# A change to a kernel

A Trainium2 kernel in raw Bass. Each change is traced through the code before it is run; then its result is given, and at the end why.

## The inputs

From the reference program:

~~~python
D_MODEL = 1024
BATCH = 1
SEQ = 512
DEPTH = 1
DEC_BATCH = 8
DEC_SEQ = 4
PAST_LEN = 4096
PAGE_SIZE = 128
PLE_DIM = 256
POOL_WIDTH = D_MODEL // 2
POOL_WINDOWS = (2, 4, 8, 16)
POOL_GROUPS = len(POOL_WINDOWS)
POOL_GROUP_DIM = POOL_WIDTH // POOL_GROUPS
POOL_STATE = max(POOL_WINDOWS) - 1
RWKV_WIDTH = D_MODEL // 2
RWKV_HEAD_DIM = 64
RWKV_HEADS = RWKV_WIDTH // RWKV_HEAD_DIM
DECAY_LORA = 64
AAA_LORA = 64
GATE_LORA = 128
SHIFT_WIDTH = 3 * RWKV_WIDTH + DECAY_LORA + AAA_LORA + GATE_LORA
SHIFT_SPLITS = (RWKV_WIDTH, 2 * RWKV_WIDTH, 3 * RWKV_WIDTH,
                3 * RWKV_WIDTH + DECAY_LORA, 3 * RWKV_WIDTH + DECAY_LORA + AAA_LORA)
IN_WIDTH = POOL_WIDTH + SHIFT_WIDTH + 2 * D_MODEL
N_GROUPS = 4
EXPERTS_PER_GROUP = 8
N_EXPERTS = N_GROUPS * EXPERTS_PER_GROUP
TOP_K_IN_GROUP = 2
D_EXPERT = 256
RMS_EPS = 1e-6
GN_EPS = 64e-5
kernel_name = "pool_rwkv7_hier_moe_ple_decode_step"
~~~

The reference program's inputs, by name, type and shape:

~~~text
x_prompt: float32 [1, 512, 1024]
x_sample: float32 [8, 4, 1024]
state_pool: float32 [1, 8, 15, 512]
state_shift: float32 [1, 8, 1792]
state_wkv: float32 [1, 8, 8, 64, 64]
p_prompt: float32 [1, 1, 512, 256]
p_sample: float32 [1, 8, 4, 256]
norm_mix: float32 [1, 1024]
w_in: float32 [1, 1024, 4352]
pool_mix: float32 [1, 4, 128, 128]
pool_scale: float32 [1, 512]
w_branch_a: float32 [1, 512, 1024]
shift_mu: float32 [1, 1792]
decay_w0: float32 [1, 512]
decay_w2: float32 [1, 64, 512]
iclr_a0: float32 [1, 512]
iclr_a2: float32 [1, 64, 512]
gate_g2: float32 [1, 128, 512]
k_k: float32 [1, 512]
k_a: float32 [1, 512]
r_k: float32 [1, 8, 64]
ln_x_w: float32 [1, 512]
ln_x_b: float32 [1, 512]
w_branch_b: float32 [1, 512, 1024]
w_out: float32 [1, 1024, 1024]
norm_ffn: float32 [1, 1024]
w_route_group: float32 [1, 1024, 4]
b_route_group: float32 [1, 4]
w_route_expert: float32 [1, 1024, 32]
b_route_expert: float32 [1, 32]
expert_gate: float32 [1, 32, 1024, 256]
expert_up: float32 [1, 32, 1024, 256]
expert_down: float32 [1, 32, 256, 1024]
norm_ple: float32 [1, 1024]
w_ple_gate: float32 [1, 1024, 1024]
w_ple_proj: float32 [1, 256, 1024]
norm_final: float32 [1024]
~~~

## The kernel

This version passes the check below. Parts that the changes do not touch are left out, as marked.

~~~python
import concourse.bass as bass
from concourse import mybir
from contextlib import ExitStack
import numpy as np
import math
F32 = mybir.dt.float32
ALU = mybir.AluOpType
ACT = mybir.ActivationFunctionType
AX = mybir.AxisListType
P = 128
D = 1024
KD = D // P
NPR, NB, TS = 512, 8, 4
NSM = NB * TS
T = NPR + NSM
HT = T // 2
H, HD = 8, 64
J = H // 2
C = NPR // HD
L = 64
NTILE = 5
ROWS = [P, P, P, P, NSM]
ZB = 14
DECAY = math.exp(-0.5)
GN_EPS = 64e-5
RMS_EPS = 1e-6
def const_layout():
    at, out = 0, {}
    for name, n in (("ident", 128), ("pair", 128), ("pairmean", 128), ("gmask", 128), ("gmask_s", 64),
                    ("bmask", 8), ("mt_s", 32), ("m_s", 32), ("up32", 32), ("inv", 64), ("eps", 1), ("seg", T)):
        out[name] = (at, n)
        at += n
    return out, at
CONST, NCONST = const_layout()
def make_consts():
    c = np.zeros((P, NCONST), np.float32)
    def put(name, a):
        at, n = CONST[name]
        c[:a.shape[0], at:at + n] = a
    p = np.arange(P)
    put("ident", np.eye(P))
    pair = (p[:, None] // 64 == p[None, :] // 64).astype(np.float32)
    put("pair", pair)
    put("pairmean", pair / 64)
    s = np.arange(64)
    strict = (s[:, None] < s[None, :]).astype(np.float32)
    incl = (s[:, None] <= s[None, :]).astype(np.float32)
    put("gmask", np.tile(np.concatenate([strict, incl], 1), (2, 1)))
    q = np.arange(32)
    same = q[:, None] // 4 == q[None, :] // 4
    ss, si = same & (q[:, None] < q[None, :]), same & (q[:, None] <= q[None, :])
    put("gmask_s", np.tile(np.concatenate([ss, si], 1).astype(np.float32), (2, 1)))
    put("bmask", np.tile((q[:, None] // 4 == np.arange(8)[None, :]).astype(np.float32), (2, 1)))
    put("mt_s", ss.astype(np.float32))
    put("m_s", ss.T.astype(np.float32))
    up = (q[:, None] < q[None, :]).astype(np.float32)
    put("up32", np.tile(up, (2, 1)))
    inv = np.stack([1.0 / np.minimum(np.arange(16) + 1, 2 << g) for g in range(4)])
    put("inv", np.tile(inv.reshape(1, 64), (P, 1)))
# ... lines 60 to 63 left out
    put("seg", np.tile(seg[None], (P, 1)))
    return c
def mixer(nc, a, o, ctx, BIG, PB, PQ, bank, kept):
    def sb(name, shape, dt=F32):
        return ctx.enter_context(nc.sbuf_tensor(name, shape, dt))
    def sem(name):
        return nc.alloc_semaphore(name=name)
    W8 = 4 * T
    slot = lambda i, n=W8: BIG[:, i * W8:i * W8 + n]
    R, K, V, SG, A, CS, KQ, NR = [slot(i).rearrange("p (j t) -> p j t", j=J) for i in range(8)]
    xt = BIG[:, 5 * W8:5 * W8 + NTILE * D].rearrange("p (n d) -> p n d", n=NTILE)
    CW = C * 128 + 64
    ARBK = sb("ARBK", [P, 2 * J * CW])
    AR = ARBK[:, 0:J * CW].rearrange("p (j x) -> p j x", j=J)
    BK = ARBK[:, J * CW:2 * J * CW].rearrange("p (j x) -> p j x", j=J)
    hT = sb("hT", [P, KD, T])
    NU = 5
# ... lines 81 to 96 left out
    rows = sb("rows", [46, P])
    vec = sb("vec", [P, 46])
    omka = sb("omka", [P, J])
    gmix = sb("gmix", [P, KD])
# ... lines 101 to 109 left out
    GL = sb("GL", [P, J, C + NB])
    c_ = lambda name: cst[:, CONST[name][0]:CONST[name][0] + CONST[name][1]]
    ident, pair, pairmean = c_("ident"), c_("pair"), c_("pairmean")
    MU, W0, A0, KKW, KAW, RKW, LNW, LNB, PSC = 0, 14, 18, 22, 26, 30, 34, 38, 42
    def view(i, off, n, parts=P):
        return BIG[0:parts, i * W8 + off:i * W8 + off + n]
# ... lines 116 to 118 left out
    MT = view(5, 0, 1024).rearrange("p (s t) -> p s t", s=32)
# ... lines 120 to 122 left out
    XA = view(7, 0, C * H * 32, 32).rearrange("p (n t) -> p n t", t=32)
    XT = BIG[0:64, 5 * W8:5 * W8 + C * H * 64].rearrange("p (n t) -> p n t", t=64)
    P2T = view(1, 0, C * H * 32, 64).rearrange("p (n t) -> p n t", t=32)
    ARZ = [view(0, 1024 * k, 1024).rearrange("p (j q x t) -> p j q x t", j=J, q=2, x=2) for k in range(2)]
    Gs = [view(1, 1024 * k, 1024).rearrange("p (h x) -> p h x", h=H) for k in range(2)]
    BKt = [view(3, 512 * k, 512) for k in range(2)]
    SAV = [view(3, 1024 + 512 * k, 512) for k in range(2)]
    RHS = view(7, 0, 512, 64)
    S0z = view(7, 512, 512).rearrange("p (j q v) -> p j q v", j=J, q=2)
    Stmp = view(7, 1024, 256).rearrange("p (j v) -> p j v", j=J)
    SoT = twa[0:64, 0:512]
    OT = pooled
    LATE = KD - 5
    plan = []
    plan += [("z", 12, "a"), ("z", 13, "a")]
    plan += [("z", 4 + j, "a") for j in range(J)]
    plan += [("lw", j, "a") for j in range(J)] + [("la", j, "a") for j in range(J)]
    plan += [("z", j, "a") for j in range(J)]
    plan += [("nrm", j, "a") for j in range(J)]
    plan += [("z", 8 + j, "a") for j in range(J)]
    plan += [("u", g, "a") for g in range(J)]
    plan += [("ga", 0, "a"), ("ga", 1, "a")]
    plan += [("mix", g, "v") for g in range(J)]
    plan += [("ba", 0, "v"), ("ba", 1, "v")]
    for m in range(2, LATE):
        plan += [("ga", m, "a"), ("ba", m, "v")]
    plan += [("bon", j, "v") for j in range(J)]
    N0 = len(plan)
    for m in range(LATE, KD):
        plan += [("ga", m, "a"), ("ba", m, "v")]
    N1 = len(plan)
    plan += [("gb", m, "a") for m in range(4)]
    plan += [("mean", j, "v") for j in range(J)] + [("gb", 4, "a")] + [("var", j, "a") for j in range(J)]
    plan += [("gb", m, "a") for m in range(5, KD)]
    plan += [("g2", j, "v") for j in range(J)]
    plan += [("bb", m, "v") for m in range(KD)]
    index = {(k, i): n for n, (k, i, _) in enumerate(plan)}
    taken = lambda n: sum(1 for q in plan[:n + 1] if q[2] == plan[n][2])
    units = []
    for kind, i, _ in plan:
        if kind == "z":
            units.append(("in", 4 + i))
        if kind == "u":
            units.append(("in", i))
        if kind == "ga":
            units.append(("in", 18 + i))
        if kind == "gb":
            units.append(("in", 26 + i))
        if kind == "ba" and i % 2 == 0:
            units.append(("ba", i))
        if kind == "bb" and i % 2 == 0:
            units.append(("bb", i))
    unit_no = {u: n for n, u in enumerate(units)}
    def unit_of(kind, i):
        if kind in ("z", "u", "ga", "gb"):
            return unit_no[("in", {"z": 4, "u": 0, "ga": 18, "gb": 26}[kind] + i)]
        if kind in ("ba", "bb"):
            return unit_no[(kind, i - i % 2)]
        return None
    last_use = {}
    for n, (kind, i, _) in enumerate(plan):
        if unit_of(kind, i) is not None:
            last_use[unit_of(kind, i)] = n
    s_const = sem("s_const"); s_rows = sem("s_rows"); s_x = [sem(f"s_x{n}") for n in range(NTILE)]
    s_gmix = sem("s_gmix"); s_shin = sem("s_shin"); s_plin = sem("s_plin"); s_lora = sem("s_lora"); s_mixw = sem("s_mixw")
# ... lines 188 to 192 left out
    s_big = sem("s_big"); s_act_took = sem("s_act_took"); s_dve_took = sem("s_dve_took")
# ... lines 194 to 204 left out
    mmd = nc.dram_tensor("mmd", (128, 32, 32), F32, kind="Internal").ap()
    xtd = nc.dram_tensor("xtd", (128, 32, 32), F32, kind="Internal").ap()
    xnd = nc.dram_tensor("xnd", (128, 32, 32), F32, kind="Internal").ap()
# ... lines 208 to 217 left out
    def took(eng, n):
        eng.wait_ge(s_act_took if plan[n][2] == "a" else s_dve_took, taken(n))
    S0S = BIG[:, 0:NB * J * 128].rearrange("p (b j q v) -> p b j q v", b=NB, j=J, q=2)
    arB = view(3, 0, W8).rearrange("p (j y) -> p j y", j=J)
    SL = BIG[0:64, 5 * W8:5 * W8 + NB * 512]
# ... lines 223 to 236 left out
    WOUT = BIG[0:64, 0:NB * 512].rearrange("p (b x) -> p b x", b=NB)
    SF = view(7, 1792, 256).rearrange("p (j v) -> p j v", j=J)
    SB = BIG[:, 2 * W8:4 * W8].rearrange("p (m t) -> p m t", m=KD)
    SQ = [zx[:, 0, 0:T], zx[:, 1, 0:T], sga[:, 0, :], sga[:, 1, :]]
    WO = ARBK[:, 0:KD * D].rearrange("p (k m) -> p k m", k=KD)
# ... lines 242 to 246 left out
    HN = BIG[:, 0:NTILE * D].rearrange("p (n d) -> p n d", n=NTILE)
    WT_N = 1 + NB
# ... lines 249 to 305 left out
    def _(pool):
        done = [0]
        def link(ins):
            done[0] += 1
            ins.then_inc(s_p, 1)
            pool.wait_ge(s_p, done[0])
# ... lines 312 to 321 left out
        for g in range(J):
# ... lines 323 to 334 left out
            while step < w:
# ... lines 336 to 341 left out
                step, k = 2 * step, 1 - k
            pool.tensor_scalar(pooled[:, g, 16:NPR], curp[:, 31:15 + NPR], 1.0 / w, None, ALU.mult)
            pool.tensor_tensor(pooled[:, g, 0:16], curp[:, 15:31], inv[:, g, :], ALU.mult)
            link(pool.tensor_scalar(pooled[:, g, NPR:T].rearrange("p (b t) -> p b t", b=NB), curs[:, :, 15:19],
                                    1.0 / w, None, ALU.mult))
            pool.tensor_tensor(pooled[:, g, :], pooled[:, g, :], ux[:, 15:15 + T], ALU.subtract).then_inc(s_pooled, 1)
            pool.wait_ge(s_pooled, g + 1)
        def split_heads(c):
            for q in range(2):
                part = slice(64 * q, 64 * q + 64)
                ins = pool.tensor_copy(ARZ[c % 2][part, :, q, :, :].rearrange("p j x t -> p j (x t)"), AR[part, :, c * 128:(c + 1) * 128])
                if q == 0:
                    link(ins)
            ins.then_inc(s_arz, 1)
            pool.wait_ge(s_arz, c + 1)
# ... lines 357 to 418 left out
    def _(act):
# ... lines 420 to 428 left out
        def square_k(j):
            act.wait_ge(s_zm, zpos[4 + j] + 1)
            nc.scalar.activation(NR[:, j, :], K[:, j, :], ACT.Square, scale=vec[:, KKW + j:KKW + j + 1]).then_inc(s_nsq, 1)
        for n, (kind, i, eng) in enumerate(plan):
            if eng != "a":
                continue
            if n == N1:
                break
            if kind == "z":
# ... lines 438 to 446 left out
            if kind in ("lw", "la"):
# ... lines 448 to 451 left out
                dst, b = (SG, W0) if kind == "lw" else (A, A0)
                nc.scalar.activation(half(dst[:, i, :]), big(n), ACT.Sigmoid, bias=vec[:, b + i:b + i + 1]).then_inc(s_act_took, 1)
            if kind == "nrm":
                act.wait_ge(s_big, n + 1)
# ... lines 456 to 482 left out
        def take_turned(c):
            act.wait_ge(s_bt, c + 1)
            if c >= 2:
                act.wait_ge(s_st, c - 1)
            nc.scalar.activation(BKt[c % 2], bank[6], ACT.Copy).then_inc(s_btc, 1)
            act.wait_ge(s_vt, c + 1)
            if c >= 2:
                act.wait_ge(s_o, c - 1)
            nc.scalar.activation(SAV[c % 2][0:64], bank[7][0:64, :], ACT.Copy).then_inc(s_vtc, 1)
        take_turned(0)
        for c in range(C):
            if c + 1 < C:
                take_turned(c + 1)
            act.wait_ge(s_sa, c + 1)
            nc.scalar.activation(SAV[c % 2][64:128], bank[1][64:128, :], ACT.Copy).then_inc(s_sac, 1)
            act.wait_ge(s_o, c + 1)
            nc.scalar.activation(OT[:, :, c * L:(c + 1) * L], bank[3][:, 0:256].rearrange("p (j t) -> p j t", j=J), ACT.Copy).then_inc(s_oc, 1)
        act.wait_ge(s_wT, 1)
        nc.scalar.activation(SoT, bank[6][0:64, :], ACT.Copy).then_inc(s_wTc, 1)
        act.wait_ge(s_vts, 1)
        nc.scalar.activation(SAVs[0:32], bank[3][0:32, :], ACT.Copy).then_inc(s_vtsc, 1)
        act.wait_ge(s_bts, 1)
        nc.scalar.activation(BKtS, bank[2][0:64, :], ACT.Copy).then_inc(s_btsc, 1)
        def take_gate(n):
            act.wait_ge(s_big, n + 1)
            nc.scalar.activation(half(SB[:, plan[n][1], :]), big(n), ACT.Sigmoid).then_inc(s_act_took, 1)
        take_gate(N1)
        act.wait_ge(s_rs, 1)
        nc.scalar.activation(RHSs, bank[0][0:32, :], ACT.Copy).then_inc(s_rsc, 1)
        act.wait_ge(s_sas, 1)
        nc.scalar.activation(SAVs[32:64], bank[1][32:64, :], ACT.Copy).then_inc(s_sasc, 1)
        act.wait_ge(s_os, 1)
        nc.scalar.activation(OsS[32:64], bank[0][32:64, :], ACT.Copy).then_inc(s_osc, 1)
        act.wait_ge(s_osT, 1)
        nc.scalar.activation(OT[:, :, NPR:T], bank[4][:, 0:128].rearrange("p (j t) -> p j t", j=J), ACT.Copy).then_inc(s_oc, 1)
        take_gate(N1 + 1)
        take_gate(N1 + 2)
        act.wait_ge(s_sn, 2 * J)
        for b in range(NB):
            act.wait_ge(s_wT, 2 + b)
            nc.scalar.activation(WOUT[:, b, :], bank[4 + b % 2][0:64, :], ACT.Copy).then_inc(s_wTc, 1)
        for n in range(N1 + 3, len(plan)):
            kind, i, eng = plan[n]
            if eng != "a":
                continue
            if kind == "gb":
                take_gate(n)
            if kind == "var":
                if i == 0:
                    for j in range(J):
                        act.wait_ge(s_dve_took, taken(index["mean", j]))
                        nc.scalar.activation(SQ[j], OT[:, j, :], ACT.Square).then_inc(s_sqo, 1)
                act.wait_ge(s_big, n + 1)
                nc.scalar.activation(half(SQ[i]), big(n), ACT.Sqrt, bias=c_("eps")).then_inc(s_act_took, 1)
        act.wait_ge(s_wout, 32)
        for n in range(NTILE):
            r = ROWS[n]
            act.wait_ge(s_new, 2 * n + 2)
            nc.scalar.activation(HN[0:r, n, :], x0[0:r, n, :], ACT.Square, accum_out=ss[0:r, n:n + 1]).then_inc(s_sqx, 1)
            act.wait_ge(s_msx, n + 1)
            nc.scalar.activation(ss[0:r, n:n + 1], ss[0:r, n:n + 1], ACT.Sqrt).then_inc(s_rtx, 1)
    @block.vector
    def _(dve):
        v = nc.vector
        done = [0]
        def link(ins):
            done[0] += 1
            ins.then_inc(s_v, 1)
            dve.wait_ge(s_v, done[0])
        link(v.memset(ss[:, :], 1.0))
        dve.wait_ge(s_sq, NTILE)
        v.tensor_scalar(ss[:, :], ss[:, :], 1.0 / D, RMS_EPS, ALU.mult, ALU.add).then_inc(s_ms, 1)
        dve.wait_ge(s_rt, 1)
        link(v.reciprocal(ss[:, :], ss[:, :]))
        for n in range(NTILE):
            v.tensor_scalar(xt[0:ROWS[n], n, :], xt[0:ROWS[n], n, :], ss[0:ROWS[n], n:n + 1], None, ALU.mult).then_inc(s_xn, 1)
        dve.wait_ge(s_vecT, 1)
        v.tensor_copy(vec[:, :], bank[4][:, 0:46]).then_inc(s_vec, 1)
        dve.wait_ge(s_vec, 1)
        link(v.tensor_scalar(omka[:, :], vec[:, KAW:KAW + J], -1.0, 1.0, ALU.mult, ALU.add))
        dve.wait_ge(s_gmix, 16)
        for g in range(2 * NTILE):
# ... lines 565 to 575 left out
        def lerp(i):
            k = zpos[i]
            n = index["z", i]
            z = zx[:, k % 2, :]
            dst = {0: R, 1: K, 2: V}[i // 4][:, i % 4, :] if i < 12 else (twa[:, :] if i == 12 else sgd[:, :])
            dve.wait_ge(s_act_took, taken(n))
            v.tensor_copy(sh[:, :, i:i + 1], z[:, NPR:NPR + 33:4].unsqueeze(2)).then_inc(s_sh, 1)
            link(v.tensor_tensor(dz[:, :], z[:, 0:T], z[:, 1:1 + T], ALU.subtract))
            link(v.tensor_tensor(dz[:, NPR:T:TS], stT[:, i, :], z[:, NPR + 1:1 + T:TS], ALU.subtract))
            v.scalar_tensor_tensor(dst, dz[:, :], vec[:, MU + i:MU + i + 1], z[:, 1:1 + T], ALU.mult, ALU.add).then_inc(s_zm, 1)
            dve.wait_ge(s_zm, k + 1)
        flat = lambda x: x.rearrange("p j t -> p (j t)")
# ... lines 588 to 598 left out
        for j in range(J):
            last = v.tensor_scalar(KQ[:, j, :], K[:, j, :], vec[:, KKW + j:KKW + j + 1], None, ALU.mult)
        dve.wait_ge(s_act_took, taken(index["nrm", 3]))
        link(v.tensor_scalar(flat(NR), flat(NR), 1e-12, None, ALU.max))
        link(v.reciprocal(flat(NR), flat(NR)))
        v.scalar_tensor_tensor(flat(KQ), flat(KQ), -1.0, flat(NR), ALU.mult, ALU.mult).then_inc(s_cs, 1)
# ... lines 605 to 607 left out
        def take_mix(g):
            n = index["mix", g]
            dve.wait_ge(s_big, n + 1)
            v.tensor_scalar(half(pooled[:, g, :]), big(n), vec[:, PSC + g:PSC + g + 1], None, ALU.mult).then_inc(s_dve_took, 1)
        def take_ba(m):
            n = index["ba", m]
            dve.wait_ge(s_act_took, taken(index["ga", m]))
            dve.wait_ge(s_big, n + 1)
            v.tensor_tensor(half(merged[:, m, :]), big(n), half(sga[:, m % 2, :]), ALU.mult).then_inc(s_dve_took, 1)
# ... lines 617 to 633 left out
        for j in range(J):
            last = v.tensor_scalar(A[:, j, :], A[:, j, :], vec[:, KAW + j:KAW + j + 1], omka[:, j:j + 1], ALU.mult, ALU.add)
        link(last)
        link(v.tensor_tensor(flat(K), flat(K), flat(A), ALU.mult))
# ... lines 638 to 644 left out
        for j in range(J):
            v.scalar_tensor_tensor(KQ[:, j, :], R[:, j, :], vec[:, RKW + j:RKW + j + 1], K[:, j, :], ALU.mult, ALU.mult).then_inc(s_rkk, 1)
        for j in range(J):
            n = index["bon", j]
# ... lines 649 to 659 left out
        BETWEEN = (8, 18, 25, 29)
# ... lines 661 to 669 left out
        def take_gram(c):
            for r in range(2):
                dve.wait_ge(s_gg, 2 * c + r + 1)
                if c == 0 and r == 0:
                    dve.wait_ge(s_xo, 4)
                if c >= 2:
                    dve.wait_ge(s_o, c - 1)
                v.tensor_tensor(Gs[c % 2][:, 4 * r:4 * r + 4, :], bank[4 + r].rearrange("p (h x) -> p h x", h=4), gm, ALU.mult).then_inc(s_gc, 1)
# ... lines 678 to 693 left out
        dve.wait_ge(s_sz, 1)
        for r in range(4):
            dve.wait_ge(s_slT, r + 1)
            s = bank[4 + r % 2].rearrange("p (b j v) -> p b j v", b=2, j=J)
            for q in range(2):
                for b in range(2):
                    last = v.tensor_copy(S0S[64 * q:64 * q + 64, 2 * r + b, :, q, :], s[64 * q:64 * q + 64, b])
            last.then_inc(s_s0s, 1)
        dve.wait_ge(s_gs, 1)
        v.tensor_tensor(GsS, bank[6][0:64, :].rearrange("p (h x) -> p h x", h=H), c_("gmask_s")[0:64].unsqueeze(1).to_broadcast([64, H, 64]), ALU.mult).then_inc(s_gsc, 1)
        dve.wait_ge(s_ms_, 1)
        wide = lambda x: x.rearrange("p (h t) -> p h t", h=H)
        v.tensor_tensor(wide(MTs), wide(bank[7][0:32, 0:256]), c_("mt_s")[0:32].unsqueeze(1).to_broadcast([32, H, 32]), ALU.mult)
        link(v.tensor_tensor(wide(Ms), wide(bank[7][0:32, 256:512]), c_("m_s")[0:32].unsqueeze(1).to_broadcast([32, H, 32]), ALU.mult))
        dve.wait_ge(s_wTc, 1)
        link(v.tensor_tensor(wide(Xs), wide(MTs), ident[0:32, 0:32].unsqueeze(1).to_broadcast([32, H, 32]), ALU.add))
        dve.wait_ge(s_v, done[0])
        v.tensor_copy(GL[:, 0:1, 0:1], GL[:, 0:1, 0:1]).then_inc(s_msc, 1)
        dve.wait_ge(s_m2, 1)
        link(v.tensor_copy(M2s, bank[4][0:32, 0:256]))
        v.tensor_tensor(Xs, Xs, M2s, ALU.add).then_inc(s_m2c, 1)
        dve.wait_ge(s_m2c, 1)
        dve.wait_ge(s_m3, 1)
        v.tensor_tensor(Xs, Xs, bank[5][0:32, 0:256], ALU.add).then_inc(s_xs, 1)
        for h in range(H):
            j, q = h // 2, h % 2
            dve.wait_ge(s_sts, h + 1)
            sn = Sn[64 * q:64 * q + 64, j]
            link(v.tensor_tensor(sn, bank[6 + j % 2][64 * q:64 * q + 64, :].rearrange("p (b v) -> p b v", b=NB), S0S[64 * q:64 * q + 64, :, j, q, :], ALU.add))
            v.tensor_tensor(sn, sn, GL[64 * q:64 * q + 64, j, C:C + NB].unsqueeze(2).to_broadcast([64, NB, 64]), ALU.mult).then_inc(s_sn, 1)
        for j in range(J):
            n = index["mean", j]
            dve.wait_ge(s_big, n + 1)
            v.tensor_tensor(half(OT[:, j, :]), half(OT[:, j, :]), big(n), ALU.subtract).then_inc(s_dve_took, 1)
        for j in range(J):
            dve.wait_ge(s_act_took, taken(index["var", j]))
            link(v.reciprocal(SQ[j], SQ[j]))
            link(v.tensor_tensor(OT[:, j, :], OT[:, j, :], SQ[j], ALU.mult))
            link(v.tensor_scalar(OT[:, j, :], OT[:, j, :], vec[:, LNW + j:LNW + j + 1], vec[:, LNB + j:LNB + j + 1], ALU.mult, ALU.add))
            link(v.tensor_tensor(OT[:, j, :], OT[:, j, :], A[:, j, :], ALU.add))
            n = index["g2", j]
            dve.wait_ge(s_big, n + 1)
            v.tensor_tensor(half(OT[:, j, :]), half(OT[:, j, :]), big(n), ALU.mult).then_inc(s_yb, 1)
            dve.wait_ge(s_yb, j + 1)
            v.tensor_copy(GL[:, 0:1, 0:1], GL[:, 0:1, 0:1]).then_inc(s_dve_took, 1)
        for m in range(KD):
            n = index["bb", m]
            dve.wait_ge(s_act_took, taken(index["gb", m]))
            dve.wait_ge(s_big, n + 1)
            v.tensor_tensor(half(SB[:, m, :]), half(SB[:, m, :]), big(n), ALU.mult).then_inc(s_dve_took, 1)
            dve.wait_ge(s_dve_took, taken(n))
            v.tensor_tensor(merged[:, m, :], merged[:, m, :], SB[:, m, :], ALU.add).then_inc(s_gn, 1)
        def norm_tile(n):
            r = ROWS[n]
            dve.wait_ge(s_sqx, n + 1)
            v.tensor_scalar(ss[0:r, n:n + 1], ss[0:r, n:n + 1], 1.0 / D, RMS_EPS, ALU.mult, ALU.add).then_inc(s_msx, 1)
            dve.wait_ge(s_rtx, n + 1)
            link(v.reciprocal(ss[0:r, n:n + 1], ss[0:r, n:n + 1]))
            v.tensor_scalar(HN[0:r, n, :], x0[0:r, n, :], ss[0:r, n:n + 1], None, ALU.mult)
        dve.wait_ge(s_res, 16 * NTILE)
        for g in range(2 * NTILE):
            n, q = g // 2, g % 2
            dve.wait_ge(s_xo2, g + 1)
            x = x0[0:ROWS[n], n, 512 * q:512 * q + 512]
            v.tensor_tensor(x, x, bank[4 + g % 4][0:ROWS[n], :], ALU.add).then_inc(s_new, 1)
            if q and n:
                norm_tile(n - 1)
        norm_tile(NTILE - 1)
    @block.tensor
    def _(pe):
        pe.wait_ge(s_const, 16)
# ... lines 765 to 779 left out
        pe.wait_ge(s_hT, 2 * NTILE)
        def group(n):
            kind, i, _ = plan[n]
            if n >= 2:
                took(pe, n - 2)
            u = unit_of(kind, i)
            if u is not None:
                pe.wait_ge(s_unit[u % NU], 16 * (u // NU + 1))
            if kind in ("z", "u", "ga", "gb"):
                wt = ring[:, u % NU, :].rearrange("p (k m) -> p k m", k=KD)
                ops = [(wt[:, k, :], hT[:, k, :]) for k in range(KD)]
            if kind in ("ba", "bb"):
                wt = ring[:, u % NU, :].rearrange("p (k m) -> p k m", k=4)
                rhs = pooled if kind == "ba" else OT
                if (kind, i) == ("ba", 0):
                    pe.wait_ge(s_dve_took, taken(index["mix", 3]))
                if (kind, i) == ("bb", 0):
                    pe.wait_ge(s_yb, J)
                ops = [(wt[:, k, (i % 2) * P:(i % 2) * P + P], rhs[:, k, :]) for k in range(J)]
            if kind in ("lw", "la"):
                pe.wait_ge(s_twa, 1)
                pe.wait_ge(s_zero, 4)
                pe.wait_ge(s_lora, 48)
                ops = [((w2z if kind == "lw" else a2z)[:, i * P:(i + 1) * P], twa[:, :])]
            if kind == "nrm":
                pe.wait_ge(s_nsq, i + 1)
                ops = [(pair, NR[:, i, :])]
            if kind == "mix":
                pe.wait_ge(s_mixw, 16)
                pe.wait_ge(s_pooled, i + 1)
                ops = [(mixw[:, i, :], pooled[:, i, :])]
            if kind == "bon":
                pe.wait_ge(s_rkk, i + 1)
                ops = [(pair, KQ[:, i, :])]
            if kind == "mean":
                pe.wait_ge(s_oc, C + 1)
                ops = [(pairmean, OT[:, i, :])]
            if kind == "var":
                pe.wait_ge(s_sqo, i + 1)
                ops = [(pairmean, SQ[i])]
            if kind == "g2":
                ops = [(g2w[:, i * P:(i + 1) * P], sgd[:, :])]
            for h in range(2):
                for k, (w, x) in enumerate(ops):
                    last = pe.matmul(PB[n % 2][:, h, 0:HT], w, x[:, h * HT:(h + 1) * HT], start=(k == 0), stop=(k == len(ops) - 1))
            last.then_inc(s_big, 1)
        for n in range(N0):
            if plan[n][:2] == ("lw", 0):
# ... lines 828 to 831 left out
                last.then_inc(s_plTp, 1)
            group(n)
            if plan[n][:2] == ("mix", 3):
                pe.wait_ge(s_sh, ZB)
# ... lines 836 to 845 left out
        for c in range(C):
# ... lines 847 to 851 left out
            last.then_inc(s_g1, 1)
        for n in range(N0, N1):
            group(n)
        pe.wait_ge(s_xld, 48)
        pe.wait_ge(s_az0, 2)
# ... lines 857 to 895 left out
        prepare(0)
        took(pe, N1 - 1)
        took(pe, N1 - 2)
        def from_values(c):
            k = c % 2
            pe.wait_ge(s_gc, 2 * c + 2)
            pe.wait_ge(s_vtc, c + 1)
            if c:
                pe.wait_ge(s_rhsc, c)
            for h in range(H):
                pe.matmul(bank[0][0:64, h * 64:h * 64 + 64], Gs[k][0:64, h, 0:64], SAV[k][0:64, h * 64:h * 64 + 64],
                          start=(h == 0), stop=False, skip_group_check=True)
# ... lines 908 to 952 left out
        last.then_inc(s_bts, 1)
        group(N1)
        pe.wait_ge(s_sl, 16)
        pe.wait_ge(s_gc, 2 * C)
# ... lines 957 to 972 left out
            last = pe.matmul(bank[7][0:32, 256 + h * 32:288 + h * 32], arzS[:, h // 2, h % 2, 0:32], BKs[:, h // 2, 1, :], start=True, stop=True)
        last.then_inc(s_ms_, 1)
        pe.wait_ge(s_msc, 1)
        pe.wait_ge(s_s0s, 4)
        for h in range(H):
            last = pe.matmul(bank[4][0:32, h * 32:h * 32 + 32], Ms[:, h * 32:h * 32 + 32], MTs[:, h * 32:h * 32 + 32], start=True, stop=True)
        last.then_inc(s_m2, 1)
        took(pe, N1)
        for b in range(NB):
            for j in range(J):
                pe.matmul(bank[0][0:64, j * 128:(j + 1) * 128], arB[:, j, b * 64:b * 64 + 64], S0S[:, b, j].rearrange("p q v -> p (q v)"),
                          start=(b == 0 and j == 0), stop=False, skip_group_check=True)
        pe.wait_ge(s_m2c, 1)
        for h in range(H):
            last = pe.matmul(bank[5][0:32, h * 32:h * 32 + 32], Ms[:, h * 32:h * 32 + 32], M2s[:, h * 32:h * 32 + 32], start=True, stop=True)
        last.then_inc(s_m3, 1)
        pe.wait_ge(s_gsc, 1)
        pe.wait_ge(s_vtsc, 1)
        for h in range(H):
            last = pe.matmul(bank[0][0:32, h * 64:h * 64 + 64], GsS[0:32, h, 0:32], SAVs[0:32, h * 64:h * 64 + 64], start=False, stop=True, skip_group_check=True)
        last.then_inc(s_rs, 1)
        pe.wait_ge(s_rsc, 1)
        pe.wait_ge(s_xs, 1)
        for h in range(H):
            last = pe.matmul(bank[1][32:64, h * 64:h * 64 + 64], Xs[:, h * 32:h * 32 + 32], RHSs[:, h * 64:h * 64 + 64], start=True, stop=True)
        last.then_inc(s_sas, 1)
        pe.wait_ge(s_sasc, 1)
        for h in range(H):
            last = pe.matmul(bank[0][32:64, h * 64:h * 64 + 64], GsS[:, h, 32:64], SAVs[:, h * 64:h * 64 + 64], start=False, stop=True, skip_group_check=True)
        last.then_inc(s_os, 1)
        pe.wait_ge(s_btsc, 1)
        for h in range(H):
            j, q = h // 2, h % 2
            pe.wait_ge(s_sm, h + 1)
            if h == 0:
                pe.wait_ge(s_gsc, 1)
            if h >= 4:
                pe.wait_ge(s_sn, h - 3)
            pe.matmul(bank[6 + j % 2][64 * q:64 * q + 64, :], BKtS[:, h * 64:h * 64 + 64], SAVm[h % 2].rearrange("p b v -> p (b v)"), start=True, stop=True).then_inc(s_sts, 1)
        pe.wait_ge(s_osc, 1)
        for j in range(J):
            last = pe.transpose(bank[4][:, j * 32:j * 32 + 32], OsS[32:64, j * 128:(j + 1) * 128], ident[32:64, 32:64])
        last.then_inc(s_osT, 1)
        for n in range(N1 + 1, N1 + 3):
            group(n)
        pe.wait_ge(s_sn, 2 * J)
        pe.wait_ge(s_oc, C + 1)
        for b in range(NB):
            if b >= 2:
                pe.wait_ge(s_wTc, b)
            for j in range(J):
                last = pe.transpose(bank[4 + b % 2][0:64, j * 128:(j + 1) * 128], Sn[:, j, b, :], ident)
            last.then_inc(s_wT, 1)
        for n in range(N1 + 3, len(plan)):
            group(n)
        pe.wait_ge(s_gn, KD)
        pe.wait_ge(s_wo, 16)
        pe.wait_ge(s_wTc, WT_N)
        for g in range(2 * NTILE):
            n, q = g // 2, g % 2
            r = ROWS[n]
            if g >= 4:
                pe.wait_ge(s_new, g - 3)
            for k in range(KD):
                last = pe.matmul(bank[4 + g % 4][0:r, :], merged[:, k, n * P:n * P + r], WO[:, k, 512 * q:512 * q + 512], start=(k == 0), stop=(k == KD - 1))
            last.then_inc(s_xo2, 1)
E_ALL, G_ALL, EPG = 32, 4, 8
DE = 256
CAP = 64
NOV = 16
NBLK = E_ALL + NOV
U = 4
PLE = 256
def const_layout_moe():
    at, out = 0, {}
    for name, n in (("ident", 128), ("ones", 128), ("tri", 128), ("valid", 5), ("rev4", 4), ("rev8", 8), ("idx32", 32),
                    ("thr8", 8), ("thr4", 4), ("idx16", 16)):
        out[name] = (at, n)
        at += n
    return out, at
CONST2, NCONST2 = const_layout_moe()
def make_consts_moe():
    c = np.zeros((P, NCONST2), np.float32)
    p = np.arange(P)
    def put(name, a):
        at, n = CONST2[name]
        c[:, at:at + n] = a
    put("ident", np.eye(P))
    put("ones", 1.0)
    put("tri", (p[:, None] < p[None, :]).astype(np.float32))
    valid = np.ones((P, 5))
    valid[NSM:, 4] = 0
# ... lines 1065 to 1072 left out
def emb_views(BIG):
    w = NTILE * D
    pin = BIG[:, w:w + NTILE * PLE].rearrange("p (n d) -> p n d", n=NTILE)
    w += NTILE * PLE
    return pin, BIG[:, w:w + 2 * D].rearrange("p (k m) -> p k m", k=2)
def load_for_experts(sp, a, kept, done):
    cst, wr, gffn, gple, bias = kept
    sp.dma_start(cst[:, :], a["consts2"]).then_inc(done, 16)
    sp.dma_start(gffn[:, :], a["norm_ffn"][0].rearrange("(p k) -> p k", k=KD)).then_inc(done, 16)
    sp.dma_start(gple[:, :], a["norm_ple"][0].rearrange("(p k) -> p k", k=KD)).then_inc(done, 16)
    sp.dma_start(wr[:, :, 0:4], a["w_route_group"][0].rearrange("(p k) e -> p k e", k=KD)).then_inc(done, 16)
    sp.dma_start(wr[:, :, 4:36], a["w_route_expert"][0].rearrange("(p k) e -> p k e", k=KD)).then_inc(done, 16)
    sp.dma_start(bias[:, 0:4], a["b_route_group"][0].partition_broadcast(P)).then_inc(done, 16)
    sp.dma_start(bias[:, 4:36], a["b_route_expert"][0].partition_broadcast(P)).then_inc(done, 16)
    return 7 * 16
def load_embeddings(sp, a, BIG, done):
    pin, wproj = emb_views(BIG)
    for n in range(NTILE):
        src = a["p_prompt"][0, 0, n * P:(n + 1) * P, :] if n < 4 else a["p_sample"][0].rearrange("b t d -> (b t) d")
        sp.dma_start(pin[0:ROWS[n], n, :], src).then_inc(done, 16)
    sp.dma_start(wproj, a["w_ple_proj"][0].rearrange("(k p) m -> p k m", p=P)).then_inc(done, 16)
    return (NTILE + 1) * 16
def experts(nc, a, o, ctx, BIG, bank, kept):
    def sb(name, shape, dt=F32):
        return ctx.enter_context(nc.sbuf_tensor(name, shape, dt))
    def sem(name):
        return ctx.enter_context(nc.semaphore("m_" + name))
    EARLY = 4
# ... lines 1101 to 1103 left out
    HN = BIG[:, 0:NTILE * D].rearrange("p (n d) -> p n d", n=NTILE)
    PP = HN
# ... lines 1106 to 1119 left out
    WG = wf[:, 0:KD * D].rearrange("p (k m) -> p k m", k=KD)
# ... lines 1121 to 1127 left out
    LT = sb("LT", [36, T])
    rt = sb("rt", [P, 2450])
    at = [0]
    def small(n, dt=None, **dims):
        x = rt[:, at[0]:at[0] + n]
        at[0] += n
        return x
# ... lines 1135 to 1151 left out
    hd = nc.dram_tensor("hd", (T, D), F32, kind="Internal").ap()
    tabd = nc.dram_tensor("tabd", (CAP * NBLK, 1), U32, kind="Internal").ap()
    yd = nc.dram_tensor("yd", (NBLK * CAP, D), F32, kind="Internal").ap()
# ... lines 1155 to 1157 left out
    S = {n: sem(n) for n in names}
# ... lines 1159 to 1163 left out
    def load_expert(sp, k, e):
        gu = wexp[:, k, 0:4096].rearrange("p (k q f) -> p k q f", k=KD, q=2)
        src = lambda name: a[name][0][bass.ds(e, 1)] if not isinstance(e, int) else a[name][0][e:e + 1]
        sp.dma_start(gu[:, :, 0, :], src("expert_gate").rearrange("o (p k) f -> p (o k) f", k=KD)).then_inc(s_w[k], 16)
        sp.dma_start(gu[:, :, 1, :], src("expert_up").rearrange("o (p k) f -> p (o k) f", k=KD)).then_inc(s_w[k], 16)
        sp.dma_start(wexp[:, k, 4096:6144].rearrange("p (k m) -> p k m", k=2),
                     src("expert_down").rearrange("o (p k) m -> p (o k) m", k=2)).then_inc(s_w[k], 16)
# ... lines 1171 to 1199 left out
    def _(pool):
# ... lines 1201 to 1207 left out
        for i in range(2):
            pool.wait_ge(S["pos"], i + 1)
            for n in range(NTILE):
                pool.indirect_dma_start(tabd, bass.IndirectOffsetOnAxis(ap=ipos[i][0:ROWS[n], n:n + 1], axis=0), tok[0:ROWS[n], n:n + 1], None).then_inc(S["tab1"], 16)
        pool.wait_ge(S["tab1"], 16 * 2 * NTILE)
        pool.dma_start(idxT[:, :], tabd.rearrange("(r b) o -> r (b o)", r=CAP)).then_inc(S["idx"], 16)
# ... lines 1214 to 1219 left out
        with pool.Fori(0, n_turns) as i:
            for k in range(U):
# ... lines 1222 to 1225 left out
                pool.nop().then_inc(S["idxok"], 1)
                pool.indirect_dma_start(xg[x], None, hd, bass.IndirectOffsetOnAxis(ap=idxc[:, x:x + 1], axis=0)).then_inc(s_xg[x], 16)
        pool.wait_ge(S["fill"], 16)
        pool.wait_ge(s_st[0], 16 * 2 * n_turns)
        pool.wait_ge(s_st[1], 16 * 2 * n_turns)
        pool.nop().then_inc(S["idxok"], 1)
        for n in range(NTILE):
            for i in range(2):
                g = 2 * n + i
                if g >= 4:
                    pool.wait_ge(S["ygf"], g - 3)
                pool.indirect_dma_start(yg[g % 4][0:ROWS[n]], None, yd, bass.IndirectOffsetOnAxis(ap=irow[i][0:ROWS[n], n:n + 1], axis=0)).then_inc(s_yg[g % 4], 16)
    @block.scalar
    def _(act):
        A_ = nc.scalar.activation
        def take_embedding(n):
            act.wait_ge(S["pTt"], n + 1)
            A_(pT[:, :, n * P:n * P + ROWS[n]], bank[4 + n % 2][:, 0:256].rearrange("p (k t) -> p k t", k=2)[:, :, 0:ROWS[n]], ACT.Copy).then_inc(S["pTc"], 1)
        def take_projection(g):
            n, q = g // 2, g % 2
            act.wait_ge(S["pp"], g + 1)
            A_(PP[0:ROWS[n], n, 512 * q:512 * q + 512], bank[4 + g % 4][0:ROWS[n], :], ACT.Copy).then_inc(S["ppc"], 1)
# ... lines 1248 to 1267 left out
        def sigm(b, x):
            act.wait_ge(S["gu"], b + 3)
            if not isinstance(b, int) or b:
                act.wait_ge(S["mul"], b)
            A_(sg[x], bank[2 + x][0:64, 0:DE], ACT.Sigmoid).then_inc(S["sig"], 1)
        def take_hidT(b, x):
            act.wait_ge(S["ht"], b + 1)
            A_(hidT[x], bank[1][:, 0:128].rearrange("p (k t) -> p k t", k=2), ACT.Copy).then_inc(S["htc"], 1)
        def take_y(b, x, turn):
            act.wait_ge(S["dn"], b + 1)
            if not isinstance(turn, int) or turn:
                act.wait_ge(s_st[x], turn)
            A_(yb[x][:, 0:512], bank[4 + 2 * x][0:64, :], ACT.Copy)
            A_(yb[x][:, 512:1024], bank[5 + 2 * x][0:64, :], ACT.Copy).then_inc(S["ybc"], 1)
        def store_y(b, x):
            act.wait_ge(S["ybc"], b + 1)
            act.dma_start(yd[bass.ds(b * CAP, CAP), :] if not isinstance(b, int) else yd[b * CAP:(b + 1) * CAP, :], yb[x]).then_inc(s_st[x], 16)
# ... lines 1285 to 1287 left out
        def step(i, k):
            b = U * i + k
            sigm(b, k % 2)
            take_y(b - 1, (k + 1) % 2, 16 * (2 * i + (k - 1) // 2))
            take_hidT(b, k % 2)
            store_y(b - 1, (k + 1) % 2)
# ... lines 1294 to 1309 left out
        def gate_sigmoid(g):
            n, r = g // 2, ROWS[g // 2]
            act.wait_ge(S["gt"], g + 1)
            if g >= 2:
                act.wait_ge(S["plus"], g - 1)
            A_(sgp[g % 2][0:r], bank[4 + g % 4][0:r, :], ACT.Sigmoid).then_inc(S["sgt"], 1)
        def last_norm(n):
            r = ROWS[n]
            act.wait_ge(S["plus"], 2 * n + 2)
            A_(sq[0:r, n, :], X1[0:r, n, :], ACT.Square, accum_out=ssq[0:r, n:n + 1]).then_inc(S["rms2"], 1)
            act.wait_ge(S["fs"], n + 1)
            A_(ssq[0:r, n:n + 1], ssq[0:r, n:n + 1], ACT.Sqrt).then_inc(S["fr"], 1)
# ... lines 1322 to 1328 left out
    def _(dve):
        v = nc.vector
        done = [0]
        def link(ins):
            done[0] += 1
            ins.then_inc(S["v"], 1)
            dve.wait_ge(S["v"], done[0])
        def bc(x, *shape):
            return x.to_broadcast(list(shape))
        v.memset(Lg, 0.0)
        def take_turned(g, gain, base):
            n, q = g // 2, g % 2
            r = ROWS[n]
            dve.wait_ge(S["xT" if base == 0 else "tt"], g + 1)
            v.tensor_tensor(hT[:, 4 * q:4 * q + 4, n * P:n * P + r], bank[g % 2].rearrange("p (k t) -> p k t", k=4)[:, :, 0:r],
                            bc(gain[:, 4 * q:4 * q + 4].unsqueeze(2), P, 4, r), ALU.mult).then_inc(S["hT" if base == 0 else "ttc"], 1)
# ... lines 1345 to 1351 left out
        def first_best(x, best, hot, rev, n, work):
            link(v.tensor_reduce(best, x, AX.X, ALU.max))
            link(v.tensor_tensor(work, x, bc(best.unsqueeze(2), P, 5, n), ALU.is_equal))
            link(v.tensor_tensor(work, work, bc(rev.unsqueeze(1), P, 5, n), ALU.mult))
            link(v.tensor_reduce(mx, work, AX.X, ALU.max))
            link(v.tensor_tensor(hot, work, bc(mx.unsqueeze(2), P, 5, n), ALU.is_equal))
# ... lines 1358 to 1374 left out
        dve.wait_ge(S["dc"], 1)
        link(v.tensor_scalar(p1, dd, 1.0, None, ALU.add))
        link(v.reciprocal(p1, p1))
        link(v.tensor_tensor(p1, p1, pg, ALU.mult))
# ... lines 1379 to 1393 left out
        link(v.tensor_reduce(eo, eo16, AX.X, ALU.add))
        link(v.tensor_scalar(eo, eo, float(E_ALL - 1), None, ALU.min))
        v.tensor_copy(inb, nbj)
        v.tensor_copy(ieo, eo)
        for i, E in ((0, E1), (1, E2)):
# ... lines 1399 to 1402 left out
            link(v.tensor_reduce(rq, th, AX.X, ALU.add))
            link(v.tensor_scalar(isov, rq, 1.0, None, ALU.min))
            link(v.tensor_tensor(blk, ovb, rq, ALU.add))
            link(v.scalar_tensor_tensor(blk, blk, float(E_ALL - 1), eid, ALU.add, ALU.subtract))
# ... lines 1407 to 1417 left out
        def take_x(b, x):
            dve.wait_ge(S["xgt"], b + 1 + U)
            dve.wait_ge(S["gu"], b + 1)
            v.tensor_tensor(xgT[x], bank[0].rearrange("p (k t) -> p k t", k=KD), bc(gffn[:, :].unsqueeze(2), P, KD, CAP), ALU.mult).then_inc(S["xtc"], 1)
        def swiglu(b, x):
            dve.wait_ge(S["sig"], b + 1)
            v.tensor_tensor(sg[x], sg[x], bank[2 + x][0:64, 0:DE], ALU.mult).then_inc(S["xx"], 1)
            dve.wait_ge(S["xx"], b + 1)
            v.tensor_tensor(hid[x], sg[x], bank[2 + x][0:64, DE:2 * DE], ALU.mult).then_inc(S["mul"], 1)
# ... lines 1427 to 1429 left out
        def step(i, k, more):
            b = U * i + k
            swiglu(b, k % 2)
            if more:
                take_x(b + 1, (k + 1) % 2)
# ... lines 1435 to 1440 left out
        for n in range(NTILE):
# ... lines 1442 to 1448 left out
            v.tensor_copy(nbj, nbj).then_inc(S["add"], 1)
# ... lines 1450 to 1453 left out
            if n >= 2:
                dve.wait_ge(S["tt"], 2 * n - 2)
            v.tensor_scalar(xn[n % 2][0:r], X1[0:r, n, :], ssq[0:r, n:n + 1], None, ALU.mult).then_inc(S["x"], 1)
            if n:
                take_turned(2 * n - 2, gple, 1)
# ... lines 1459 to 1462 left out
        def add_embedding(g):
            n, q = g // 2, g % 2
            r = ROWS[n]
            dve.wait_ge(S["sgt"], g + 1)
            link(v.tensor_tensor(sgp[g % 2][0:r], sgp[g % 2][0:r], PP[0:r, n, 512 * q:512 * q + 512], ALU.mult))
            x = X1[0:r, n, 512 * q:512 * q + 512]
            v.tensor_tensor(x, x, sgp[g % 2][0:r], ALU.add).then_inc(S["plus"], 1)
        def last_norm(n):
            r = ROWS[n]
            dve.wait_ge(S["rms2"], n + 1)
            v.tensor_scalar(ssq[0:r, n:n + 1], ssq[0:r, n:n + 1], 1.0 / D, RMS_EPS, ALU.mult, ALU.add).then_inc(S["fs"], 1)
            dve.wait_ge(S["fr"], n + 1)
            link(v.reciprocal(ssq[0:r, n:n + 1], ssq[0:r, n:n + 1]))
            v.scalar_tensor_tensor(X1[0:r, n, :], X1[0:r, n, :], ssq[0:r, n:n + 1], gf[0:r], ALU.mult, ALU.mult).then_inc(S["y"], 1)
# ... lines 1477 to 1492 left out
        def turn_embedding(n):
            r = ROWS[n]
            if n >= 2:
                pe.wait_ge(S["pTc"], n - 1)
            for k in range(2):
                last = pe.transpose(bank[4 + n % 2][:, k * P:k * P + r], pin[0:r, n, k * P:(k + 1) * P], ident[0:r, 0:r])
            last.then_inc(S["pTt"], 1)
        def project_embedding(g):
            n, q = g // 2, g % 2
            r = ROWS[n]
            if g >= 4:
                pe.wait_ge(S["ppc"], g - 3)
            for k in range(2):
                last = pe.matmul(bank[4 + g % 4][0:r, :], pT[:, k, n * P:n * P + r], wproj[:, k, 512 * q:512 * q + 512], start=(k == 0), stop=(k == 1))
            last.then_inc(S["pp"], 1)
# ... lines 1508 to 1537 left out
        def turn(b, x, w, turn_no):
            pe.wait_ge(s_xg[w], turn_no)
            if not isinstance(b, int) or b:
                pe.wait_ge(S["xtc"], b)
            pe.nop().then_inc(S["xgok"], 1)
            for k in range(KD):
                last = pe.transpose(bank[0][:, k * CAP:(k + 1) * CAP], xg[w][:, k:D:KD], ident[0:CAP, 0:CAP])
            last.then_inc(S["xgt"], 1)
        def gate_up(b, x, w, turn_no):
            pe.wait_ge(S["xtc"], b + 1)
            pe.wait_ge(s_w[w], turn_no)
            gu = wexp[:, w, 0:4096].rearrange("p (k f) -> p k f", k=KD)
            for k in range(KD):
                last = pe.matmul(bank[2 + x][0:CAP, :], xgT[x][:, k, :], gu[:, k, :], start=(k == 0), stop=(k == KD - 1))
            last.then_inc(S["gu"], 1)
        def turn_hidden(b, x):
            pe.wait_ge(S["mul"], b + 1)
            if not isinstance(b, int) or b:
                pe.wait_ge(S["htc"], b)
            pe.nop().then_inc(S["hidok"], 1)
            for k in range(2):
                last = pe.transpose(bank[1][:, k * CAP:(k + 1) * CAP], hid[x][:, k:DE:2], ident[0:CAP, 0:CAP])
            last.then_inc(S["ht"], 1)
        def down(b, x, w, first):
            pe.wait_ge(S["htc"], b + 1)
            if not first:
                pe.wait_ge(S["ybc"], b - 1)
            dn = wexp[:, w, 4096:6144].rearrange("p (k m) -> p k m", k=2)
            for q in range(2):
                for k in range(2):
                    last = pe.matmul(bank[4 + 2 * x + q][0:CAP, :], hidT[x][:, k, :], dn[:, k, 512 * q:512 * q + 512], start=(k == 0), stop=(k == 1))
            last.then_inc(S["dn"], 1)
# ... lines 1570 to 1573 left out
        def step(i, k, more, first=False):
            b = U * i + k
            gate_up(b, k % 2, k % U, 48 * (i + k // U + 1))
            if more:
                turn(b + 1, (k + 1) % 2, (k + 1) % U, 16 * (i + (k + 1) // U + 1))
            down(b - 1, (k + 1) % 2, k - 1, first)
            turn_hidden(b, k % 2)
# ... lines 1581 to 1588 left out
        def turn_normed(n):
            r = ROWS[n]
            pe.wait_ge(S["x"], n + 1)
            for g in (2 * n, 2 * n + 1):
                if g >= 2:
                    pe.wait_ge(S["ttc"], g - 1)
                for k in range(4):
                    last = pe.transpose(bank[g % 2][:, k * P:k * P + r], xn[n % 2][0:r, 4 * (g % 2) + k:D:KD], ident[0:r, 0:r])
                last.then_inc(S["tt"], 1)
        def gate(n):
            r = ROWS[n]
            pe.wait_ge(S["ttc"], 2 * n + 2)
            for g in (2 * n, 2 * n + 1):
                if g >= 4:
                    pe.wait_ge(S["sgt"], g - 3)
                for k in range(KD):
                    last = pe.matmul(bank[4 + g % 4][0:r, :], hT[:, k, n * P:n * P + r], WG[:, k, 512 * (g % 2):512 * (g % 2) + 512], start=(k == 0), stop=(k == KD - 1))
                last.then_inc(S["gt"], 1)
# ... lines 1607 to 1618 left out
def program(nc, a, o):
    with ExitStack() as ctx:
        BIG = ctx.enter_context(nc.sbuf_tensor("BIG", [P, 8 * 4 * T], F32))
        kept = [ctx.enter_context(nc.sbuf_tensor(n, s, F32)) for n, s in
                (("cst2", [P, NCONST2]), ("wr", [P, KD, 36]), ("gffn", [P, KD]), ("gple", [P, KD]), ("bias", [P, 36]))]
        PB = [ctx.enter_context(nc.psum_tensor(f"PB{i}", [P, 2, 512], F32)) for i in range(2)]
        PQ = [ctx.enter_context(nc.psum_tensor(f"PQ{i}", [P, 512], F32)) for i in range(4)]
        bank = [PB[0][:, 0, :], PB[0][:, 1, :], PB[1][:, 0, :], PB[1][:, 1, :]] + [q[:, :] for q in PQ]
# ... lines 1627 to 1631 left out
def kernel(**inputs):
# ... lines 1633 to 1636 left out
    for n, x in dict(inputs, consts=make_consts(), consts2=make_consts_moe()).items():
        x = np.ascontiguousarray(x)
        arrays["in_" + n] = x
        a[n] = nc.dram_tensor("in_" + n, x.shape, mybir.dt.from_np(x.dtype), kind="ExternalInput").ap()
    o = {}
    for n, s in (("y_prompt", (1, NPR, D)), ("y_sample", (NB, TS, D)), ("pool_prompt", (1, 1, 15, 512)), ("shift_prompt", (1, 1, 1792)),
                 ("wkv_prompt", (1, 1, 8, 64, 64)), ("pool_sample", (1, 8, 15, 512)), ("shift_sample", (1, 8, 1792)), ("wkv_sample", (1, 8, 8, 64, 64))):
        o[n] = nc.dram_tensor("out_" + n, s, F32, kind="ExternalOutput").ap()
# ... lines 1645 to 1648 left out
~~~

## The check

Each version is built for the chip and then run in the instruction-level simulator with its race detector on. The run must end, and the outputs must be finite and agree with the reference within bounds. A version can fail by a data race, a semaphore race, a deadlock, NaN or inf, wrong values, a read of memory that it has not written, or a refusal by the build. The simulator fills memory that was never written with NaN and refuses most reads of bytes that still belong to an earlier tile. The race detector takes semaphore waits and drains, with what follows from them, as order. Queue order serves between TensorE's matmuls and transposes, except in the row-tile case below; on another engine it does not order a compute instruction's write after an earlier compute instruction's read, whatever the distance. It also counts as data races, when nothing orders them, two engines on one PSUM bank and 32-partition quadrant, reads included; two matmuls from different row tiles of one tiling mode into one bank and quadrant; and two Pool instructions in which different Q7 cores both read or both write the same 16 partitions, the cores being counted from each operand's start partition. A wait on an engine's compute instruction covers its earlier compute instructions. Most reads of SBUF or PSUM bytes last written under another tensor's name are refused, padding included.

## Change 1, to the kernel above

~~~diff
--- before.py
+++ after.py
@@ -513,15 +513,16 @@
         nc.scalar.activation(SAVs[32:64], bank[1][32:64, :], ACT.Copy).then_inc(s_sasc, 1)
         act.wait_ge(s_os, 1)
         nc.scalar.activation(OsS[32:64], bank[0][32:64, :], ACT.Copy).then_inc(s_osc, 1)
+        take_gate(N1 + 1)
         act.wait_ge(s_osT, 1)
         nc.scalar.activation(OT[:, :, NPR:T], bank[4][:, 0:128].rearrange("p (j t) -> p j t", j=J), ACT.Copy).then_inc(s_oc, 1)
-        take_gate(N1 + 1)
-        take_gate(N1 + 2)
+        for n in range(N1 + 2, N1 + 5):
+            take_gate(n)
         act.wait_ge(s_sn, 2 * J)
         for b in range(NB):
             act.wait_ge(s_wT, 2 + b)
             nc.scalar.activation(WOUT[:, b, :], bank[4 + b % 2][0:64, :], ACT.Copy).then_inc(s_wTc, 1)
-        for n in range(N1 + 3, len(plan)):
+        for n in range(N1 + 5, len(plan)):
             kind, i, eng = plan[n]
             if eng != "a":
                 continue
@@ -1001,6 +1002,7 @@
             last = pe.matmul(bank[0][32:64, h * 64:h * 64 + 64], GsS[:, h, 32:64], SAVs[:, h * 64:h * 64 + 64], start=False, stop=True, skip_group_check=True)
         last.then_inc(s_os, 1)
         pe.wait_ge(s_btsc, 1)
+        group(N1 + 1)
         for h in range(H):
             j, q = h // 2, h % 2
             pe.wait_ge(s_sm, h + 1)
@@ -1013,7 +1015,7 @@
         for j in range(J):
             last = pe.transpose(bank[4][:, j * 32:j * 32 + 32], OsS[32:64, j * 128:(j + 1) * 128], ident[32:64, 32:64])
         last.then_inc(s_osT, 1)
-        for n in range(N1 + 1, N1 + 3):
+        for n in range(N1 + 2, N1 + 5):
             group(n)
         pe.wait_ge(s_sn, 2 * J)
         pe.wait_ge(s_oc, C + 1)
@@ -1023,7 +1025,7 @@
             for j in range(J):
                 last = pe.transpose(bank[4 + b % 2][0:64, j * 128:(j + 1) * 128], Sn[:, j, b, :], ident)
             last.then_inc(s_wT, 1)
-        for n in range(N1 + 3, len(plan)):
+        for n in range(N1 + 5, len(plan)):
             group(n)
         pe.wait_ge(s_gn, KD)
         pe.wait_ge(s_wo, 16)
~~~

### Trace

1. The diff, hunk by hunk.
 - ACT, first hunk: `take_gate(N1 + 1)` moves before the `s_osT` wait. `take_gate` then runs for n in `range(N1 + 2, N1 + 5)`, and the tail loop starts at N1+5. It touches `big(n)` in `PB`, `SB`, `s_big` and `s_act_took`.
 - PE, second hunk: `group(N1 + 1)` goes in after `pe.wait_ge(s_btsc, 1)`, before the `s_sts` loop.
 - PE, third hunk: the mid groups become `range(N1 + 2, N1 + 5)`.
 - PE, fourth hunk: the tail starts at N1+5.

2. The numbers. LATE = 3. Plan lengths: 2+4 = 6, lw/la 14, z 18, nrm 22, z 26, u 30, ga 32, mix 36, ba 38, ga2/ba2 40, bon 44 = N0. Five ga/ba pairs give N1 = 54. Then 54..57 are gb0..gb3, 58..61 are mean0..mean3, 62 is gb4 and 63..66 are var0..var3. `PB[n % 2]` puts 54, 56 and 58 on banks 0 and 1, and 55 and 57 on banks 2 and 3.

3. Does moved group 55 overwrite live PSUM? It writes banks 2 and 3. ACT reads bank 3 for `SAVs` (`s_vtsc`), and PE has waited on that before `s_rs`. ACT reads bank 2 for `BKtS` (`s_btsc`), which PE waits on in the line just above. `took(pe, 53)` was met before. The banks are free.

4. Does the move of gate 55 close a cycle? PE issues group 55 once `s_btsc` is 1. ACT raises that before `take_gate(N1)`, and reaches `take_gate(55)` after `s_os`, which PE sent earlier. Neither waits on the `s_sts` loop. No cycle here. The gate writes `SB[:, 1, :]`, columns 544 to 1087 of slot 2. Some sample buffers are defined in left-out lines, so whether one shares those columns cannot be settled.

5. Groups 56 and 57. Group 56 writes banks 0 and 1. `pe.wait_ge(s_osc, 1)` orders it after the `OsS` read of bank 0, and `took(pe, 54)` covers the first gate. Group 57 has `took(pe, 55)`. On ACT both are true gates, i = 2 and 3, filling `SB[:, 2, :]` and `SB[:, 3, :]`. `arB` fills slot 3, that is SB 4..7, so these two miss it. They close.

6. The last trip, n = 58. On PE, `kind == "mean"` waits `s_oc >= C + 1`. ACT sends that increment after the `s_osT` copy, before its gates 56 to 58, so PE proceeds. `took(pe, 56)` is met by ACT. PE multiplies `pairmean` by `OT[:, 0, :]` into banks 0 and 1 and raises `s_big` to 59.

7. What does ACT do at n = 58? `take_gate` tests no kind: it waits `s_big >= 59`, then writes `half(SB[:, plan[n][1], :])` from `big(n)` with Sigmoid and increments `s_act_took`. `plan[58]` is `("mean", 0, "v")`, so it reads banks 0 and 1 and writes `SB[:, 0, :]`, which already holds gate 0 from n = 54.

8. Who else reads group 58? DVE, in the mean loop: `dve.wait_ge(s_big, n + 1)` with n = 58, then `v.tensor_tensor(half(OT[:, j, :]), half(OT[:, j, :]), big(n), ALU.subtract)`. Does anything order the two? DVE's earlier waits are the `s_sts` ones and its own; none waits on ACT's increment for n = 58. ACT's read waits on `s_big` only, not on `s_dve_took`. Its following `s_sn` wait comes after the read. Both engines therefore read the same banks over all partitions unordered. The Trainium skill's PSUM page says ScalarE-read with VectorE-read on one bank and quadrant raises a collision, and the check counts it.

9. Further on: group 60 reuses banks 0 and 1 after `took(pe, 58)`, which waits only `s_dve_took`, as `plan[58][2]` is "v". ACT's read is not covered by that wait. `s_act_took` is one ahead of `taken(n)` from gb4 onward, so waits for 62 and the var groups can pass early. `SB[:, 0, :]` holds the sigmoid of a mean when bb0 multiplies it, so the values would also be wrong.

10. Could a hang come first? The extra increment only makes `s_act_took` waits pass sooner, and every group from 54 onward is still issued once. The tail on ACT skips "v" kinds from 59 on. No missing increment appears.

11. Weighing: the double read of banks 0 and 1 for group 58 is unordered on every schedule and precedes the wrong gate values at the output. The early count and the overwritten gate rank behind. The expected failure is a data race on PSUM between ACT and DVE.

Verdict before the run: it fails with a data race (chance of passing: 2 in 100).

### Result

The version failed with a data race.

~~~text
PsumBankConflict: PSUM bank conflict (core 0): Activation READ(PB0) and the earlier DVE READ(PB0) both use PSUM bank 0, partitions 0-31, and nothing orders them: the earlier instruction is DVE instruction #311 and engine Activation is only synchronized with DVE instructions through #302.
Prior Instruction I-1327 : DVE TensorTensor wait:S[s_big]>=59 out=[dt.float32@pooled_set:[[2176, 128], [1, 544]]] in=[dt.float32@pooled_set:[[2176, 128], [1, 544]], dt.float32@PB0_set:[[1024, 128], [512, 2], [1, 272]]] op=AluOpType.subtract  update:S[s_dve_took]++1
Current Instruction I-676 : ACT Activation wait:S[s_big]>=59 out=[dt.float32@BIG_set+4352:[[17408, 128], [1, 544]]] in=[dt.float32@PB0_set:[[1024, 128], [512, 2], [1, 272]], 0, 1, 0] func=ActivationFunctionType.Sigmoid  update:S[s_act_took]++1
~~~

## Trying a fix

Steps 7 and 8 found this: `PB0` bank 0, partitions 0-31, is read by DVE I-1327 (instruction #311) and ACT I-676, both waiting `s_big` >= 59; ACT knows DVE only through #302. ACT's loop must end before 58, while PE may still issue that mean early for DVE.

~~~diff
--- before.py
+++ after.py
@@ -517,5 +517,5 @@
         act.wait_ge(s_osT, 1)
         nc.scalar.activation(OT[:, :, NPR:T], bank[4][:, 0:128].rearrange("p (j t) -> p j t", j=J), ACT.Copy).then_inc(s_oc, 1)
-        for n in range(N1 + 2, N1 + 5):
+        for n in range(N1 + 2, N1 + 4):
             take_gate(n)
         act.wait_ge(s_sn, 2 * J)
~~~

ACT then takes gates 56 and 57 only, so DVE alone reads group 58, `SB[:, 0, :]` keeps its gate and `s_act_took` again matches `taken(n)`. The ACT tail may start at 59, as 58 is a "v" entry. PE still issues 58 early, after `s_oc` and `took(pe, 56)`. The remaining risk is a left-out buffer under SB 1 or 3, or a weight load; the failed run reached group 58 without reporting one. Chance of passing: 91 in 100.

The patched version passed the check.

The run confirms that ending ACT's `take_gate` loop at 57 removes the conflict and shows no second fault; the patched version was not run on a chip. The patch cures the fault, adds no wait, and gives up only ACT's surplus gate: PE still issues groups 55, 57 and 58 earlier than the kernel before the change, while group 56 keeps its place after the `s_osT` transposes. It passes with the tail start at N1 + 5, since n = 58 is a "v" entry. The alias risk named in the forecast did not show.

## Why change 1 failed

The deciding rule, stated by the check, is that unordered reads by two engines of one PSUM bank and quadrant conflict. The Trainium skill's PSUM page agrees: overlapping reads raise `PSUM_COLLISION` on trn2. Before the change, ACT's direct calls stopped at N1 + 2, a true gate, and the tail's `if eng != "a"` skipped the means. By the code a chip is harmed anyway, since gate 0 is overwritten before `bb` 0 uses it (not run).

The trace in hindsight. The verdict was right, and steps 6 to 8 decided it.

One false statement, harmless to the finding. Step 8: "DVE's earlier waits are the `s_sts` ones and its own". DVE also waits, among others, on `s_wTc` from ACT, but that increment precedes ACT's gate at n = 58, so it orders nothing here.

Recounted, N1 = 54, the plan positions and the banks hold. Step 4 left open whether left-out lines alias `SB[:, 1, :]`; the patched version keeps both the moved `group(N1 + 1)` and the moved `take_gate(N1 + 1)` and passes, which speaks against such an alias.

Step 9's remark on group 60 is true of `took(pe, 58)` alone and is no second hazard: before that group PE also waits on `s_wTc` up to 7, which ACT raises only after its gate at n = 58, so ACT's read is covered there. The effects in step 9 of the overwritten gate and the surplus `s_act_took` count were not observed, as the run stopped at the race; the patched version has neither.

To carry over. When a hand-written index range over a mixed plan is widened, list the entries at both ends and check each one's kind and engine, especially if the helper called does not filter as the general loop does.
